# A change to a kernel

A Trainium2 kernel in Tile. Each change is traced through the code before it is run; then its result is given, and at the end why.

## The inputs

From the reference program:

~~~python
D_MODEL = 1024
BATCH = 1
SEQ = 256
DEPTH = 2
N_MIXERS = 3
SSD_EXPAND = 2
SSD_D_INNER = SSD_EXPAND * D_MODEL
SSD_HEADDIM = 64
SSD_N_HEADS = SSD_D_INNER // SSD_HEADDIM
SSD_N_GROUPS = 4
SSD_HEADS_PER_GROUP = SSD_N_HEADS // SSD_N_GROUPS
SSD_D_STATE = 128
SSD_CONV_WIDTH = 4
SSD_CHUNK = 128
SSD_CONV_DIM = SSD_D_INNER + 2 * SSD_N_GROUPS * SSD_D_STATE
SSD_IN_DIM = SSD_D_INNER + SSD_CONV_DIM + SSD_N_HEADS
MOBA_HEAD_DIM = 64
MOBA_N_HEADS = D_MODEL // MOBA_HEAD_DIM
MOBA_BLOCK = 256
MOBA_TOPK = 3
MOBA_Q_BLOCK = 128
CONV_KERNEL = 31
PEER_N_KEYS = 128
PEER_N_EXPERTS = PEER_N_KEYS * PEER_N_KEYS
PEER_HEADS = 8
PEER_TOPK = 16
PEER_QUERY_DIM = 256
PEER_HALF = PEER_QUERY_DIM // 2
PEER_TOKEN_BLOCK = 128
PLE_DIM = 256
LN_EPS = 1e-5
DEEPNORM_ALPHA = (2 * DEPTH) ** 0.25
DEEPNORM_BETA = (8 * DEPTH) ** -0.25
kernel_name = 'hybrid_ssd_moba_conformer_peer_deepnorm'
~~~

The reference program's inputs, by name, type and shape:

~~~text
x: float32 [1, 256, 1024]
p: float32 [2, 1, 256, 256]
ssd_w_in: float32 [1, 1024, 5152]
ssd_conv_w: float32 [1, 4, 3072]
ssd_conv_b: float32 [1, 3072]
ssd_dt_bias: float32 [1, 32]
ssd_a_log: float32 [1, 32]
ssd_d: float32 [1, 32]
ssd_norm_g: float32 [1, 2048]
ssd_w_out: float32 [1, 2048, 1024]
moba_w_qkv: float32 [1, 1024, 3072]
moba_w_out: float32 [1, 1024, 1024]
conv_w_pw1: float32 [0, 1024, 2048]
conv_b_pw1: float32 [0, 2048]
conv_w_dw: float32 [0, 31, 1024]
conv_b_dw: float32 [0, 1024]
conv_ln_g: float32 [0, 1024]
conv_ln_b: float32 [0, 1024]
conv_w_pw2: float32 [0, 1024, 1024]
peer_w_q: float32 [2, 1024, 2048]
peer_sub_keys: float32 [2, 8, 2, 128, 128]
peer_u: float32 [2, 16384, 1024]
peer_v: float32 [2, 16384, 1024]
ln_mix_g: float32 [2, 1024]
ln_mix_b: float32 [2, 1024]
ln_ffn_g: float32 [2, 1024]
ln_ffn_b: float32 [2, 1024]
ple_w_gate: float32 [2, 1024, 1024]
ple_w_proj: float32 [2, 256, 1024]
~~~

## The kernel

This version passes the check below. Parts that the changes do not touch are left out, as marked.

~~~python
from contextlib import ExitStack
import concourse.bass as bass
import concourse.tile as tile
from concourse import mybir
from concourse._compat import with_exitstack
F32 = mybir.dt.float32
F32R = mybir.dt.float32r
F16 = mybir.dt.float16
U32 = mybir.dt.uint32
AF = mybir.ActivationFunctionType
OP = mybir.AluOpType
AX = mybir.AxisListType.X
PSUM = bass.MemoryType.PSUM
DRAM = bass.MemoryType.DRAM
P = 128
T = 256
D = 1024
KD = D // P
LN_EPS = 1e-5
ALPHA = (2 * 2) ** 0.25
NEG = -1e30
PLAIN = range(6)
TAIL = 5
TURNS = (126, 127, 1, 2)
ORDER = (0, 4, 1, 5, 2, 6, 3, 7)
SPLIT = ((0, 0), (0, 1), (1, 0))
C_IDENT, C_IOTA, C_TRI, C_ALIBI, C_END = 0, 128, 256, 384, 896
P_CONVW, P_CONVB, P_D, P_NG, P_LN, P_ALOG, P_DTB, P_END = 0, 96, 120, 136, 152, 216, 248, 280
class Pace:
    def __init__(self, tc):
        self.tc = tc
        self.marks = ()
    def weave(self, main, side):
        done = 0
        for i, m in enumerate(main):
            m()
            want = len(side) * (i + 1) // len(main)
            with self.after(self.marks):
                while done < want:
                    if side[done]:
                        side[done]()
                    done += 1
    def after(self, marks):
        stack = ExitStack()
        for ins in marks:
            stack.enter_context(self.tc.issue_after(ins))
        return stack
class Net:
    def __init__(self, ctx, tc, dram):
        self.tc, self.nc, self.dram = tc, tc.nc, dram
        nc = self.nc
        pool = lambda name, **kw: ctx.enter_context(tc.tile_pool(name=name, bufs=1, **kw))
        self.const = pool("const")
        self.state = pool("state")
        self.stream = pool("stream")
        self.ps = pool("ps", space=PSUM)
        self.scratch = pool("scratch", space=DRAM)
        self.uid = 0
        self.pace = Pace(tc)
        self.weave = self.pace.weave
        self.after = self.pace.after
        self.xT = self.state.tile([P, 2, KD, T], F32R, name="xT")
        self.norm_marks = {}
        self.x_m = self.scratch.tile([P, 2, D], F32, name="x_m")
        self.x_d = [self.scratch.tile([P, 2, D], F32, name=f"x_d{i}") for i in range(2)]
        self.pp_d = [self.scratch.tile([P, 2, D], F32, name=f"pp_d{i}") for i in range(2)]
    def constants(self, pool):
        nc = self.nc
        self.ident = self.const.tile([P, P], F32, name="ident")
        nc.sync.dma_start(self.ident, self.dram["consts"][:, C_IDENT:C_IOTA])
        self.params = pool.tile([P, P_END], F32, name="params")
        nc.sync.dma_start(self.params, self.dram["params"])
        self.mhalf = self.const.tile([P, 2], F32, name="mhalf")
        nc.vector.memset(self.mhalf, -0.5)
    def iotas(self, pool):
        c = pool.tile([P, P], F32, tag="bn", bufs=1, name="iota_c")
        self.nc.sync.dma_start(c, self.dram["consts"][:, C_IOTA:C_TRI])
        self.iota = self.const.tile([P, P], F16, name="iota")
        self.nc.scalar.copy(self.iota, c)
    def name(self, s):
        self.uid += 1
        return f"{s}_{self.uid}"
    def mm(self):
        return self.ps.tile([P, 512], F32, tag="mm", bufs=2, name=self.name("mm"))
    def acc(self):
        return self.ps.tile([P, 512], F32, tag="acc", bufs=4, name=self.name("acc"))
    def accs(self):
        return [[self.acc() for _ in range(2)] for _ in range(2)]
    def aux(self):
        return self.ps.tile([P, 512], F32, tag="aux", bufs=2, name=self.name("aux"))
    def raw(self):
        return self.stream.tile([P, 1024], F32, tag="raw", bufs=4, name=self.name("raw"))
    def split(self, hi, lo, src):
        a = self.nc.scalar.copy(hi, src)
        b = self.nc.vector.tensor_tensor(lo, src, hi.bitcast(F32), op=OP.subtract)
        return a.ins, b.ins
    def chunk(self, src, w=1024, parts=1, hl=None, after=()):
        raw = self.raw()
        if hl is None:
            hl = self.stream.tile([P, 2, 1024], F32R, tag="hl", bufs=4, name=self.name("hl"))
        n = w // parts
        for k in range(parts):
            r = slice(k * n, (k + 1) * n)
            dma = self.nc.sync.dma_start(raw[:, r], src[:, r])
            with self.after(after):
                hi, lo = self.split(hl[:, 0, r], hl[:, 1, r], raw[:, r])
            self.pace.marks = (dma.ins, hi, lo)
        return hl
    def plain(self, src):
        raw = self.raw()
        dma = self.nc.sync.dma_start(raw, src)
        self.pace.marks = (dma.ins,)
        return raw
    def mm3(self, out, lhs, rhs, start, stop):
        for i, (a, b) in enumerate(SPLIT):
            self.last_mm = self.nc.tensor.matmul(out, lhs(a), rhs(b), start=start and i == 0, stop=stop and i == 2).ins
    def stationary(self, out, hl, m=P, ks=range(KD)):
        for k in ks:
            self.mm3(out, lambda a: hl[:, a, k * m:(k + 1) * m], lambda b: self.xT[:, b, k, :],
                     k == 0, k == KD - 1)
    def halves(self, out, hl, ks=range(KD)):
        o = out.rearrange("p (b t) -> p b t", b=2)
        for k in ks:
            c = slice(k * P, (k + 1) * P)
            self.nc.tensor.matmul(o, hl[:, 0, c], self.xT[:, :, k, :], start=k == 0, stop=False)
            self.nc.tensor.matmul(out[:, :T], hl[:, 1, c], self.xT[:, 0, k, :], start=False, stop=k == KD - 1)
    def moving(self, out, hl, xk, first, last, c=slice(0, 512)):
        for k in range(2):
            self.mm3(out, lambda a: xk(a, k), lambda b: hl[:, b, k * 512 + c.start:k * 512 + c.stop],
                     first and k == 0, last and k == 1)
    def xk(self, kp, tb):
        return lambda a, k: self.xT[:, a, 2 * kp + k, tb * P:(tb + 1) * P]
    def load_xT(self, j):
        raw = self.xT32[:, 2 * j:2 * j + 2, :].rearrange("p k t -> p (k t)")
        self.nc.sync.dma_start(raw, self.dram["xT"][j])
        f = lambda a: self.xT[:, a, 2 * j:2 * j + 2, :].rearrange("p k t -> p (k t)")
        self.split(f(0), f(1), raw)
    def load_gb(self, gb, which):
        src = self.dram["ln"][which].rearrange("(o j) d -> o j d", o=1).to_broadcast([P, 2, D])
        self.nc.sync.dma_start(gb, src)
    def turn(self, x, tb, h):
        pt = self.mm().rearrange("p (k t) -> p k t", k=4)
        for k in range(4):
            self.nc.tensor.transpose(pt[:, k], x[:, tb, (4 * h + k) * P:(4 * h + k + 1) * P], self.ident)
        d = lambda a: self.xT[:, a, 4 * h:4 * h + 4, tb * P:(tb + 1) * P]
        return self.split(d(0), d(1), pt)[1]
    def ln_sums(self, tb, acc, x, dump, pool, scales=None):
        nc = self.nc
        sm = pool.tile([P, 6], F32, tag="ln_s", bufs=2, name=self.name("ln_s"))
        for h in range(2):
            v = x[:, tb, h * 512:(h + 1) * 512]
            a, scale, b = (v, ALPHA, acc[h]) if scales is None else (acc[h], scales[:, tb:tb + 1], v)
            nc.vector.scalar_tensor_tensor(v, a, scale, b, op0=OP.mult, op1=OP.add, accum_out=sm[:, h:h + 1])
        mean, neg, var = sm[:, 2:3], sm[:, 3:4], sm[:, 4:5]
        nc.vector.tensor_scalar(neg, sm[:, 0:1], sm[:, 1:2], -1.0 / D, op0=OP.add, op1=OP.mult)
        nc.vector.tensor_scalar(mean, sm[:, 0:1], sm[:, 1:2], 1.0 / D, op0=OP.add, op1=OP.mult)
        square = nc.scalar.activation(dump, x[:, tb, :], AF.Square, bias=neg, accum_out=var).ins
        return mean, var, square
    def ln_scale(self, tb, sums, x, gb, junks, keep=None, turns=True):
        nc = self.nc
        mean, var, square = sums
        junk = junks[:, tb]
        for h in range(2):
            c = slice(h * 512, (h + 1) * 512)
            nc.vector.scalar_tensor_tensor(junk[:, c], x[:, tb, c], mean, gb[:, 0, c], op0=OP.subtract, op1=OP.mult)
        nc.vector.tensor_scalar(var, var, 1.0 / D, LN_EPS, op0=OP.mult, op1=OP.add)
        nc.gpsimd.tensor_tensor(var, var, self.mhalf[:, :1], op=OP.pow)
        for h in range(2):
            c = slice(h * 512, (h + 1) * 512)
            last = nc.vector.scalar_tensor_tensor(x[:, tb, c], junk[:, c], var, gb[:, 1, c], op0=OP.mult, op1=OP.add).ins
            if turns:
                last = self.turn(x, tb, h)
# ... lines 173 to 175 left out
    def layer_norm(self, tb, acc, x, gb, junks, dump, pool):
        self.ln_scale(tb, self.ln_sums(tb, acc, x, dump, pool), x, gb, junks, turns=False)
    def ple_load(self, i, pool):
        self.pT = pool.tile([P, 2, 2, T], F32R, tag="ce", bufs=4, name="pT")
        raw = self.raw()[:, :512]
        self.nc.sync.dma_start(raw, self.dram["pT"][i])
        f = lambda a: self.pT[:, a].rearrange("p k t -> p (k t)")
        self.split(f(0), f(1), raw)
        tile = lambda: pool.tile([P, 2, 1024], F32R, tag="ac", bufs=4, name=self.name("ppw"))
        self.ppw = [self.chunk(self.dram["w_pp"][i, h], hl=tile()) for h in range(2)]
    def end_mixer(self, i, accs, x, gb, dump, pool, last, lhs, scales=None):
        for tb in range(2):
            for n, (h, kp, hl, tbs) in enumerate(last):
                if tb not in tbs:
                    continue
                final = not any(h == q[0] for q in last[n + 1:])
                first = scales is not None and not any(h == q[0] for q in last[:n])
                self.moving(accs[tb][h], hl, lhs(kp, tb), first, final)
        junks = pool.tile([P, 2, D], F32, tag="nhl", bufs=2, name="junks")
        sums = [self.ln_sums(tb, accs[tb], x, dump, pool, scales) for tb in range(2)]
        self.ln_scale(0, sums[0], x, gb, junks, self.x_d[i])
        self.pr = pool.tile([P, 2, D], F32, tag="ac", bufs=4, name="pr")
        def project(tb, h):
            pp = self.aux() if h == 0 else self.acc()
            self.moving(pp, self.ppw[h], lambda a, k: self.pT[:, a, k, tb * P:(tb + 1) * P], True, True)
            c = slice(h * 512, (h + 1) * 512)
            self.nc.scalar.copy(self.pr[:, tb, c], pp)
            self.nc.sync.dma_start(self.pp_d[i][:, tb, c], self.pr[:, tb, c])
        for tb, h in ((0, 0), (1, 0), (0, 1)):
            project(tb, h)
        self.ln_scale(1, sums[1], x, gb, junks, self.x_d[i], turns=False)
        self.turn(x, 1, 0)
        project(1, 1)
        last = self.turn(x, 1, 1)
        self.norm_marks[1] = self.norm_marks[1][:1] + (last,)
    def ssd(self):
        nc, dram = self.nc, self.dram
        with self.tc.tile_pool(name="ssd", bufs=1) as pool:
            self.pool = pool
            self.xT32 = pool.tile([P, KD, T], F32, name="xT32")
            w_dt = pool.tile([P, 256], F32, name="w_dt")
            nc.sync.dma_start(w_dt, dram["w_dt"])
            self.load_xT(0)
            for j in range(1, 4):
                self.load_xT(j)
            self.first = self.chunk(dram["w_xbc"][16])
            self.constants(pool)
            self.ones = pool.tile([P, P], F32, name="ones")
            nc.vector.memset(self.ones, 1.0)
            self.tri = pool.tile([P, P], F32, name="tri")
            nc.sync.dma_start(self.tri, dram["consts"][:, C_TRI:C_ALIBI])
            x = pool.tile([P, 2, D], F32, name="xn")
            self.grp, self.zs, self.ns, self.ys, self.ac, self.ce, self.sq, self.rs = ({} for _ in range(8))
            self.last = []
            ins = [self.ssd_in(g) for g in range(4)]
            zs = [self.ssd_z(g) for g in range(4)]
            ssm = [self.ssd_mix(g) for g in range(4)]
            norm = [self.ssd_norm(g) for g in range(4)]
            out = [self.ssd_out(g, x) for g in range(4)]
            seg = [[lambda g=g, c=c, k=k: self.ssd_seg(g, c, slice(4 * k, 4 * k + 4)) for c in range(2) for k in range(2)]
                   for g in range(4)]
            decay = self.ssd_decay(pool, w_dt)
            self.weave(ins[0], decay)
            rows = [lambda g=g: self.ssd_rows(g) for g in range(4)]
            self.weave(ins[1], [lambda: self.iotas(pool)] + rows[:2] + seg[0] + rows[2:] + seg[1])
            exp = [lambda g=g: self.ssd_exp(g) for g in range(4)]
            self.weave(zs[0] + zs[1], seg[2] + exp[:1] + seg[3] + ssm[0][:7] + exp[1:] + ssm[0][7:])
            self.ssd_silu(0)
            self.ssd_silu(1)
            def load():
                nc.sync.dma_start(x, dram["x"].rearrange("(b p) d -> p b d", p=P))
                for tb in range(2):
                    nc.scalar.activation(x[:, tb], x[:, tb], AF.Copy, scale=ALPHA)
            def roots():
                pq = self.aux()
                with self.after((self.last_mm,)):
                    self.ssd_sums(3, pq)
                self.ssd_root(3, pq)
            self.weave(ins[2] + out[0], norm[0] + ssm[1][:4] + [load] + ssm[1][4:])
            self.weave(ins[3] + zs[2], norm[1] + ssm[2])
            self.ssd_silu(2)
            gb = pool.tile([P, 2, D], F32, tag="ac", bufs=4, name="gb")
            self.weave(zs[3], [lambda: self.load_gb(gb, 0), lambda: self.ple_load(0, pool)])
            self.ssd_silu(3)
            self.weave(out[1], norm[2] + ssm[3])
            self.weave(out[2], norm[3] + [roots])
            self.weave(out[3], [])
            dump = pool.tile([P, D], F32, tag="y", bufs=2, name="dump")
            self.end_mixer(0, self.oacc, x, gb, dump, pool, self.last,
                           lambda kp, tb: lambda a, k: self.ns[3][:, a, 2 * kp + k, tb * P:(tb + 1) * P], self.rs[3])
    def ssd_decay(self, pool, w):
        nc, prm = self.nc, self.params
        t = lambda shape, name: pool.tile(shape, F32, name=name)
        pd = self.mm()
        for k in range(KD):
            nc.tensor.matmul(pd[:32, :T], w[:, 32 * k:32 * k + 32], self.xT32[:, k, :], start=k == 0, stop=k == KD - 1)
        tmp = pool.tile([P, 4, 2, 32], F32, name="dt_tmp")
        x, e, s, s2 = (tmp[:, k] for k in range(4))
        ax, q = s2, e
        V, S = nc.vector, nc.scalar
        ea = t([P, 32], "ea")
        self.dt = t([P, 2, 32], "dt_n")
        self.acum = t([P, 2, 32], "acum")
        self.dtd = t([P, 32], "dtd")
        dta = t([P, 2, 32], "dta")
        rows = t([32, T], "acum_r")
        def start():
            V.tensor_copy(rows, pd[:32, :T])
            pt = self.aux()[:, :64].rearrange("p (c h) -> p c h", c=2)
            for c in range(2):
                nc.tensor.transpose(pt[:, c, :], rows[:, c * P:(c + 1) * P], self.ident[:32, :32])
            V.tensor_tensor(x, pt, prm[:, None, P_DTB:P_END].to_broadcast([P, 2, 32]), op=OP.add)
            V.scalar_tensor_tensor(ax, x, -1.0, x, op0=OP.mult, op1=OP.max)
            S.activation(e, ax, AF.Exp, scale=-1.0)
            S.activation(ea, prm[:, P_ALOG:P_DTB], AF.Exp)
        def series():
            V.tensor_scalar(s, e, 2.0, None, op0=OP.add)
            V.reciprocal(s, s)
            V.tensor_tensor(s, s, e, op=OP.mult)
            V.tensor_tensor(s2, s, s, op=OP.mult)
            V.tensor_scalar(q, s2, 1.0 / 19, None, op0=OP.mult)
        def horner(k):
            V.scalar_tensor_tensor(q, q, 1.0 / (2 * k + 1), s2, op0=OP.add, op1=OP.mult)
        def softplus():
            V.scalar_tensor_tensor(q, q, 1.0, s, op0=OP.add, op1=OP.mult)
            V.tensor_scalar(x, x, 0.0, None, op0=OP.max)
            V.scalar_tensor_tensor(self.dt, q, 2.0, x, op0=OP.mult, op1=OP.add)
            V.scalar_tensor_tensor(dta, self.dt, -1.0, ea[:, None, :].to_broadcast([P, 2, 32]), op0=OP.mult, op1=OP.mult)
        def sums():
            pr = self.aux()
            for c in range(2):
                nc.tensor.matmul(pr[:32, c * P:(c + 1) * P], dta[:, c, :], self.tri, start=True, stop=True)
            V.tensor_copy(rows, pr[:32, :T])
            self.rows = self.scratch.tile([32, T], F32, name="rows_d")
            nc.sync.dma_start(self.rows, rows)
            pa = self.aux()
            nc.tensor.matmul(pa[:, :64], self.tri, dta.rearrange("p c h -> p (c h)"), start=True, stop=True)
            nc.tensor.matmul(pa[:, 64:96], self.ones, dta[:, 0, :], start=True, stop=True)
            V.tensor_copy(self.acum, pa[:, :64].rearrange("p (c h) -> p c h", c=2))
            V.tensor_tensor(self.dtd, pa[:, 64:96], self.acum[:, 0, :], op=OP.subtract)
        return [start, None, series] + [lambda k=k: horner(k) for k in range(8, 0, -1)] + [softplus, sums]
    def tl(self, shape, tag, bufs, dt=F32):
        return self.pool.tile(shape, dt, tag=tag, bufs=bufs, name=self.name(tag))
    def conv(self, dst, hl, c):
        nc, prm = self.nc, self.params
        pc = self.mm()
        self.stationary(pc[:, :T], hl)
        raw = self.tl([P, T], "cv_raw", 2)
        y = self.tl([P, T], "cv_y", 2)
        w = lambda k: prm[:, P_CONVW + 4 * c + k:P_CONVW + 4 * c + k + 1]
        nc.scalar.copy(raw, pc[:, :T])
        nc.scalar.activation(y, pc[:, :T], AF.Identity, bias=prm[:, P_CONVB + c:P_CONVB + c + 1], scale=w(3))
        for k in range(3):
            d = 3 - k
            nc.vector.scalar_tensor_tensor(y[:, d:], raw[:, :T - d], w(k), y[:, d:], op0=OP.mult, op1=OP.add)
        self.last_silu = nc.scalar.activation(dst, y, AF.Silu).ins
    def ssd_in(self, g):
        def step(j):
            if j == 0:
                self.grp[g] = (self.tl([P, T], "bf", 2), self.tl([P, T], "cf", 2), self.tl([P, 4, T], "xs", 2))
            b, c, xs = self.grp[g]
            n, dst = ((16 + g, b), (20 + g, c))[j] if j < 2 else (4 * g + j - 2, xs[:, j - 2, :])
            self.conv(dst, self.first if g + j == 0 else self.chunk(self.dram["w_xbc"][n]), n)
        return [lambda j=j: step(j) for j in range(6)]
    def ssd_z(self, g):
        def step(j):
            if j == 0:
                self.zs[g] = self.tl([P, 4, T], "z", 2)
            pz = self.mm()
            if 4 * g + j in PLAIN:
                raw = self.plain(self.dram["w_z"][4 * g + j])
                for k in range(KD):
                    self.nc.tensor.matmul(pz[:, :T], raw[:, k * P:(k + 1) * P], self.xT32[:, k, :],
                                          start=k == 0, stop=k == KD - 1)
            else:
                self.stationary(pz[:, :T], self.chunk(self.dram["w_z"][4 * g + j]))
            self.nc.scalar.copy(self.zs[g][:, j, :], pz[:, :T])
        return [lambda j=j: step(j) for j in range(4)]
    def ssd_silu(self, g):
        with self.after((self.last_exp,)):
            self.nc.scalar.activation(self.zs[g], self.zs[g], AF.Silu)
    def ssd_rows(self, g):
        ac = self.ac[g] = self.tl([P, 8, 2, P], "ac", 4)
        self.nc.sync.dma_start(ac, self.rows[8 * g:8 * g + 8].rearrange("(o h) (c l) -> o h c l", o=1, c=2)
                               .to_broadcast([P, 8, 2, P]))
        self.ce[g] = self.tl([P, 8, P], "ce", 4)
    def ssd_seg(self, g, c, hs):
        nc, ac = self.nc, self.ac[g]
        if c == 1:
            nc.scalar.copy(self.ce[g][:, hs, :], ac[:, hs, 1, :])
        for h in range(hs.start, hs.stop):
            v, b = ac[:, h, c, :], self.acum[:, c, 8 * g + h:8 * g + h + 1]
            nc.vector.tensor_scalar(v, v, b, 0.0, op0=OP.subtract, op1=OP.min)
    def ssd_exp(self, g):
        nc, ac = self.nc, self.ac[g]
        with self.after((self.last_silu,)):
            if g == 0:
                nc.scalar.activation(self.dtd, self.dtd, AF.Exp)
            nc.scalar.activation(self.ce[g], self.ce[g], AF.Exp)
            self.last_exp = nc.scalar.activation(ac, ac, AF.Exp).ins
        if g == 0:
            nc.vector.tensor_tensor(self.dtd, self.dtd, self.dt[:, 0, :], op=OP.mult)
    def ssd_mix(self, g):
        nc, prm = self.nc, self.params
        hs = slice(8 * g, 8 * g + 8)
        v = {}
        def turn(px, c):
            for j in range(4):
                nc.tensor.transpose(px[:, j * P:(j + 1) * P], v["xs"][:, j, c * P:(c + 1) * P], self.ident)
        def scaled(px, tag, bufs, factor):
            x = self.tl([P, 8, 64], tag, bufs)
            nc.vector.tensor_tensor(x, px.rearrange("p (h q) -> p h q", h=8), factor.to_broadcast([P, 8, 64]), op=OP.mult)
            return x
        def enter():
            v["bf"], v["cf"], v["xs"] = self.grp[g]
            p, px = self.aux(), self.aux()
            with self.after((self.last_mm,)):
                for c in range(2):
                    sl = slice(c * P, (c + 1) * P)
                    nc.tensor.matmul(p[:, sl], v["bf"][:, sl], v["cf"][:, sl], start=True, stop=True)
                nc.tensor.transpose(p[:, T:T + P], v["bf"][:, :P], self.ident)
                if g:
                    self.ssd_sums(g - 1, p[:, 384:388])
                turn(px, 0)
            if g:
                self.ssd_root(g - 1, p[:, 384:388])
            v["bn"] = self.tl([P, P], "bn", 1)
            nc.scalar.copy(v["bn"], p[:, T:T + P])
            v["xe"] = scaled(px, "xe", 1, self.dtd[:, hs, None])
            v["x", 0] = scaled(px, "xd", 4, self.dt[:, 0, hs, None])
            v["cb"] = self.tl([P, 2, P], "cbm", 2)
            nc.vector.tensor_tensor(v["cb"], p[:, :T].rearrange("p (c l) -> p c l", c=2),
                                    self.tri[:, None, :].to_broadcast([P, 2, P]), op=OP.mult)
        def weights(c):
            e = self.ac[g][:, :, c, :]
            nc.vector.tensor_tensor(e, e, v["cb"][:, c:c + 1, :].to_broadcast([P, 8, P]), op=OP.mult)
        def carry():
            px, pst = self.aux(), self.aux()
            with self.after((self.last_mm,)):
                nc.tensor.matmul(pst, v["bn"], v["xe"].rearrange("p h q -> p (h q)"), start=True, stop=True)
                turn(px, 1)
            v["x", 1] = scaled(px, "xd", 4, self.dt[:, 1, hs, None])
            v["st"] = self.tl([P, 512], "st", 2)
            nc.scalar.copy(v["st"], pst)
        def decayed():
            ce = self.ce[g]
            nc.vector.tensor_tensor(ce, ce, v["cf"][:, None, P:].to_broadcast([P, 8, P]), op=OP.mult)
        def heads():
            y = self.ys[g] = self.tl([P, 4, T], "y", 2)
            py = [self.aux().rearrange("p (j c l) -> p j c l", j=2, c=2) for _ in range(2)]
            lanes = lambda j: [(2 * j + k, py[j // 2][64 * k:64 * k + 64, j % 2]) for k in range(2)]
            with self.after((self.last_mm,)):
                for j in range(4):
                    for c in range(2):
                        for h, o in lanes(j):
                            nc.tensor.matmul(o[:, c], v["x", c][:, h, :], self.ac[g][:, h, c, :], start=True, stop=c == 0)
                    for h, o in lanes(j):
                        nc.tensor.matmul(o[:, 1], v["st"][:, 64 * h:64 * h + 64], self.ce[g][:, h, :], start=False, stop=True)
            for j in range(4):
                nc.vector.scalar_tensor_tensor(y[:, j, :], v["xs"][:, j, :], prm[:, P_D + 4 * g + j:P_D + 4 * g + j + 1],
                                               py[j // 2][:, j % 2].rearrange("p c l -> p (c l)"), op0=OP.mult, op1=OP.add)
        return [enter, lambda: weights(0), None, carry, lambda: weights(1), decayed, None, heads]
    def ssd_norm(self, g):
        nc, prm = self.nc, self.params
        def gate(j):
            y = self.ys[g][:, j, :]
            nc.vector.tensor_tensor(y, y, self.zs[g][:, j, :], op=OP.mult)
            if j == 0:
                self.ns[g] = self.tl([P, 2, 4, T], "nhl", 2, F32R)
                self.sq[g] = self.tl([P, T], "sq", 2)
                nc.scalar.activation(self.sq[g], y, AF.Square)
            else:
                t = self.tl([P, T], "sqt", 2)
                nc.scalar.activation(t, y, AF.Square)
                nc.gpsimd.tensor_tensor(self.sq[g], self.sq[g], t, op=OP.add)
            n, gain = self.ns[g], prm[:, P_NG + 4 * g + j:P_NG + 4 * g + j + 1]
            hi = n[:, 0, j, :]
            nc.scalar.activation(hi, y, AF.Identity, scale=gain)
            nc.vector.scalar_tensor_tensor(n[:, 1, j, :], y, gain, hi.bitcast(F32), op0=OP.mult, op1=OP.subtract)
        return [lambda j=j: gate(j) for j in range(4)]
    def ssd_sums(self, g, pq):
        for tb in range(2):
            self.nc.tensor.matmul(pq[:, 2 * tb:2 * tb + 2], self.sq[g][:, tb * P:(tb + 1) * P], self.ones[:, :2],
                                  start=True, stop=True)
    def ssd_root(self, g, pq):
        nc = self.nc
        rs = self.rs[g] = self.tl([P, 2], "rs", 2)
        nc.vector.tensor_scalar(rs, pq[:, 0:4:2], 1.0 / 512, LN_EPS, op0=OP.mult, op1=OP.add)
        nc.gpsimd.tensor_tensor(rs, rs, self.mhalf, op=OP.pow)
    def ssd_out(self, g, x):
        def step(kp, h):
            hl = self.chunk(self.dram["w_so"][(2 * g + kp) * 2 + h])
            if kp + h == 0:
                self.oacc = self.accs()
            if g == 3:
                self.last.append((h, kp, hl, (0, 1)))
                return
            for tb in range(2):
                acc = self.oacc[tb][h]
                self.moving(acc, hl, lambda a, k: self.ns[g][:, a, 2 * kp + k, tb * P:(tb + 1) * P], kp == 0, kp == 1)
                if kp:
                    v = x[:, tb, h * 512:(h + 1) * 512]
                    self.nc.vector.scalar_tensor_tensor(v, acc, self.rs[g][:, tb:tb + 1], v, op0=OP.mult, op1=OP.add)
        return [lambda kp=kp, h=h: step(kp, h) for kp in range(2) for h in range(2)]
    def value_head(self):
        acc = [self.acc() for _ in range(2)]
        hls = [self.chunk(self.dram["w_v"][kp], after=self.norm_marks[1]) for kp in range(4)]
        for kp in range(4):
            self.moving(acc[0], hls[kp], self.xk(kp, 0), kp == 0, kp == 3)
        self.head = (acc, hls)
    def moba(self):
        nc, dram = self.nc, self.dram
        with self.tc.tile_pool(name="moba", bufs=1) as pool:
            self.pool = pool
            alibi = pool.tile([P, 2, T], F32, name="alibi")
            v = pool.tile([P, 2, D], F32, name="v")
            ks = {}
            def value(h):
# ... lines 494 to 503 left out
                for tb in range(2):
                    nc.scalar.copy(v[:, tb, h * 512:(h + 1) * 512], acc[tb])
            qs = {}
            halves = (range(KD // 2), range(KD // 2, KD))
            def project(into, n):
                p, hl = self.mm(), self.chunk(dram["w_qk"][n])
                def half(i):
                    self.halves(p, hl, halves[i])
                    if i:
                        t, low = self.tl([P, T], "qk"[n % 2], 2), self.tl([P, T], "low", 2)
                        into[n // 2] = t
                        nc.scalar.copy(low, p[:, T:])
                        nc.vector.tensor_tensor(t, p[:, :T], low, op=OP.add)
                return half
# ... lines 518 to 521 left out
            def softmax(j, psc):
                lg, mx, sm = self.tl([P, 2, 2, T], "lg", 2), self.tl([P, 2, 2], "mx", 2), self.tl([P, 2, 2], "sm", 2)
                for h2 in range(2):
                    slope = 2.0 ** (-8.0 * (2 * j + h2 + 1) / 16)
                    for tb in range(2):
                        w = (tb + 1) * P
                        src = psc[h2][:, (T, 0)[tb]:(T, 0)[tb] + w]
                        nc.vector.scalar_tensor_tensor(lg[:, h2, tb, :w], alibi[:, tb, :w], 8.0 * slope, src,
                                                       op0=OP.mult, op1=OP.add)
                for h2 in range(2):
# ... lines 532 to 540 left out
                for tb in range(2):
                    l = lg[:, :, tb, :(tb + 1) * P]
                    nc.vector.tensor_tensor(l, l, sm[:, :, tb, None].to_broadcast([P, 2, (tb + 1) * P]), op=OP.mult)
                probs[j] = lg
            def meet(vj, sj):
# ... lines 546 to 548 left out
                with self.after((self.last_mm,)):
                    if pt:
                        for n, (tb, sb) in enumerate(((0, 0), (1, 0), (1, 1))):
                            for h2 in range(2):
                                cs = slice(vj * P + 64 * h2, vj * P + 64 * h2 + 64)
                                ins = nc.tensor.matmul(banks[tb][64 * h2:64 * h2 + 64, 384:], v[:, sb, cs], pt[h2][:, n],
                                                       start=sb == 0, stop=sb == tb)
                    if sj is not None:
                        for tb in range(2):
                            w = (tb + 1) * P
                            for h2 in range(2):
                                r = slice(64 * h2, 64 * h2 + 64)
                                ins = nc.tensor.matmul(banks[h2][:, (T, 0)[tb]:(T, 0)[tb] + w], qs[sj][r, tb * P:w],
                                                       ks[sj][r, :w], start=True, stop=True)
                if pt:
# ... lines 564 to 566 left out
                    for tb in range(2):
                        c = slice(tb * P, tb * P + P)
                        self.split(a[:, 0, vj % 2, c], a[:, 1, vj % 2, c], banks[tb][:, 384:])
                if sj is not None:
                    softmax(sj, banks)
                return (ins.ins,)
            def turns(j):
                lg = probs[j]
                pt = [self.aux()[:, :384].rearrange("p (b t) -> p b t", b=3) for _ in range(2)]
                with self.after((self.last_mm,)):
                    for h2 in range(2):
                        for b, (tb, sb) in enumerate(((0, 0), (1, 0), (1, 1))):
                            ins = nc.tensor.transpose(pt[h2][:, b, :], lg[:, h2, tb, sb * P:(sb + 1) * P], self.ident)
                probs[j] = {}
                for h2 in range(2):
                    probs[j][h2] = self.tl([P, 3, P], "pt", 3)
                    nc.scalar.copy(probs[j][h2], pt[h2])
                return (ins.ins,)
            lhs = lambda kp, tb: lambda a, k: at[kp][:, a, k, tb * P:(tb + 1) * P]
            outs = {}
            def out(kp, h, tbs=(0, 1)):
                if (kp, h) not in outs:
                    outs[kp, h] = self.chunk(dram["w_mo"][kp * 2 + h])
                for tb in tbs:
                    self.moving(oacc[tb][h], outs[kp, h], lhs(kp, tb), kp == 0, False)
            value(0)
            with self.after(self.pace.marks):
# ... lines 594 to 609 left out
            for j in range(8):
# ... lines 611 to 634 left out
                if j == 4:
                    gb = pool.tile([P, 2, D], F32, tag="ac", bufs=4, name="gb")
                    with self.after(self.pace.marks):
                        self.load_gb(gb, 2)
                        x = pool.tile([P, 2, D], F32, name="x")
# ... lines 640 to 644 left out
            dump = pool.tile([P, D], F32, tag="lg", bufs=2, name="dump")
            self.end_mixer(1, oacc, x, gb, dump, pool, last, lhs)
    def peer(self, i):
        nc, dram = self.nc, self.dram
        with self.tc.tile_pool(name=f"peer{i}", bufs=1) as pool:
# ... lines 650 to 658 left out
            def query(hc):
# ... lines 660 to 663 left out
                if hc < 4:
                    with self.after(self.pace.marks[:1]):
                        c = slice(4 * hc * P, (4 * hc + 4) * P)
                        nc.sync.dma_start(keys.rearrange("p c n -> p (c n)")[:, c], dram["keys"][i][:, c])
                qs[hc] = s2[:, 2048 + 256 * (hc % 4):2304 + 256 * (hc % 4)]
                low = s2[:, 3072 + 256 * (hc % 4):3328 + 256 * (hc % 4)]
                nc.scalar.copy(low, pq[:, T:])
                nc.vector.tensor_tensor(qs[hc], pq[:, :T], low, op=OP.add)
            def score(hc):
                q = qs[hc]
                pss = self.aux()[:, :T].rearrange("p (b n) -> p b n", b=2)
                for tb in range(2):
                    nc.tensor.matmul(pss[:, tb], q[:, tb * P:(tb + 1) * P], keys[:, hc, :], start=True, stop=True)
                nc.scalar.copy(sc[:, :, hc, :], pss)
            ofs = [4096]
            def small(*shape, dt=F32):
                n = 1
                for d in shape:
                    n *= d
                v = s3[:, ofs[0]:ofs[0] + n]
                ofs[0] += n
                if dt != F32:
                    v = v.bitcast(dt)
                names = "abc"[:len(shape)]
                return v.rearrange(f"p ({' '.join(names)}) -> p {' '.join(names)}",
                                   **{n: d for n, d in zip(names, shape)})
# ... lines 690 to 702 left out
            ranks = small(64).bitcast(F16).rearrange("p (i k) -> p i k", k=8)
            route.append(lambda: nc.scalar.copy(ranks, self.iota[:, :16, None].to_broadcast([P, 16, 8])))
            def top16(src, vals, idx):
                nc.vector.max(vals[:, :8], src)
                nc.vector.max_index(idx[:, :8], vals[:, :8], src)
                nc.vector.match_replace(out=src, in_to_replace=vals[:, :8], in_values=src, imm_value=-3e38)
                nc.vector.max(vals[:, 8:], src)
                nc.vector.max_index(idx[:, 8:], vals[:, 8:], src)
            def combine(tb):
                nc.vector.tensor_copy(if16[tb], i16[tb])
                v = v16[tb].rearrange("p (h c) k -> p h c k", c=2)
                cand = sc[:, tb].rearrange("p c n -> p (c n)").rearrange("p (h i j) -> p h i j", h=8, i=16)
                nc.vector.tensor_tensor(cand, v[:, :, 0, :, None].to_broadcast([P, 8, 16, 16]),
                                        v[:, :, 1, None, :].to_broadcast([P, 8, 16, 16]), op=OP.add)
            def gates(tb):
                b, m = best[tb], mx[tb]
                nc.vector.tensor_scalar(pij[tb], pos[tb], 4, None, op0=OP.logical_shift_right)
                nc.vector.tensor_copy(ph16[tb][:, 0], pij[tb])
                nc.vector.tensor_scalar(pij[tb], pos[tb], 15, None, op0=OP.bitwise_and)
                nc.vector.tensor_copy(ph16[tb][:, 1], pij[tb])
                nc.vector.tensor_copy(m, b[:, :, 0:1])
                nc.vector.tensor_tensor(b, b, m.to_broadcast([P, 8, 16]), op=OP.subtract)
                nc.scalar.activation(b, b, AF.Exp)
                nc.vector.tensor_reduce(m, b, AX, OP.add)
                nc.vector.reciprocal(m, m)
                nc.vector.tensor_tensor(b, b, m.to_broadcast([P, 8, 16]), op=OP.mult)
            def lookup(tb, c):
                dead = sc[:, tb].rearrange("p c n -> p (c n)").bitcast(F16)
                eq, rep = (dead[:, 2048 * k:2048 * k + 2048].rearrange("p (n i k) -> p n i k", n=16, i=16) for k in range(2))
                ix = if16[tb].rearrange("p (h c) k -> p h c k", c=2)[:, :, c, :, None]
                for k in range(2):
                    nc.scalar.copy(rep[:, k::2], ix.to_broadcast([P, 8, 16, 8]))
                ps = ph16[tb][:, c].rearrange("p h (a k) -> p (h a) k", a=2)
                nc.vector.tensor_tensor(eq, ranks[:, None].to_broadcast([P, 16, 16, 8]),
                                        ps[:, :, None, :].to_broadcast([P, 16, 16, 8]), op=OP.is_equal)
                nc.vector.tensor_tensor(eq, eq, rep, op=OP.mult)
                for w in (8, 4, 2):
# ... lines 740 to 742 left out
            def turn(tb):
                pt = self.aux()[:, :384].rearrange("p (b t) -> p b t", b=3)
                f = lambda a: a.rearrange("p h k -> p (h k)")
                nc.tensor.transpose(pt[:, 0], f(sel[tb][:, 0]), self.ident)
                nc.tensor.transpose(pt[:, 1], f(sel[tb][:, 1]), self.ident)
                nc.tensor.transpose(pt[:, 2], f(best[tb]), self.ident)
                ts = slice(tb * P, (tb + 1) * P)
                twin = lambda a: a[:, :, None].to_broadcast([P, P, 2])
                nc.scalar.copy(i1T[:, ts], twin(pt[:, 0]))
                nc.scalar.copy(i2T[:, ts], twin(pt[:, 1]))
                nc.scalar.activation(g2[:, 0, ts], twin(pt[:, 2]), AF.Copy, scale=4096.0)
                nc.vector.scalar_tensor_tensor(g2[:, 1, ts], twin(pt[:, 2]), 4096.0, g2[:, 0, ts], op0=OP.mult, op1=OP.subtract)
            for hc in range(16):
                for tb in range(2):
# ... lines 757 to 770 left out
            def gelu(e):
                x = act[e // 32][:, e % 32:e % 32 + 4, :].rearrange("p e t -> p (e t)")
                nc.scalar.activation(x, x, AF.Gelu_apprx_tanh)
            def expert_in(e):
# ... lines 775 to 779 left out
                self.halves(pe, self.chunk(dram["u"][i, e]))
                nc.scalar.copy(act[e // 32][:, e % 32, :], pe[:, :T])
                copied = nc.scalar.copy(cur["low"][:, e % 2, :], pe[:, T:]).ins
                if e % 2:
                    both = act[e // 32][:, e % 32 - 1:e % 32 + 1, :]
# ... lines 785 to 789 left out
            def pairs(a):
                return a.rearrange("p t (n j) -> p t n j", j=2)
            def pick(half, tg):
                ts = slice(8 * tg, 8 * tg + 8)
                twins = lambda r, n: r[:, ts, None, :].to_broadcast([P, 8, n // 2, 2])
                every = lambda r, n: r.rearrange("p (n j) -> p n j", j=2)[:, None].to_broadcast([P, 8, n // 2, 2])
                oh2 = tl([P, 8, P], F16, "oh2", 4)
                nc.vector.tensor_tensor(pairs(oh2), every(self.iota, P), twins(i2T, P), op=OP.is_equal)
# ... lines 798 to 804 left out
            def spread(tgs):
                for n, tg in enumerate(tgs):
                    oh2, a2 = gw[tg]
                    pg = gw[tg] = (self.aux if n < 2 else self.mm)().rearrange("p (t e) -> p t e", t=8)
                    for t in range(8):
                        for k in range(2):
                            nc.tensor.matmul(pg[:, t, :], oh2[:, t], a2[:, k, t], start=k == 0, stop=k == 1)
            def weigh(half, tg):
                ts = slice(8 * tg, 8 * tg + 8)
                pg = gw.pop(tg)
                for a in range(2):
                    v = act[2 * half + a][:, :, ts]
                    nc.vector.scalar_tensor_tensor(v, pg[:, :, 32 * a:32 * a + 32].rearrange("p t e -> p e t"),
                                                   2.0 ** -12, v, op0=OP.mult, op1=OP.mult)
            def gating(half):
                steps = []
                for tg in range(0, 32, 4):
                    steps += [lambda k=k: pick(half, k) for k in range(tg, tg + 4)]
                    steps += [lambda tg=tg: spread(range(tg, tg + 4)), None]
                    steps += [lambda k=k: weigh(half, k) for k in range(tg, tg + 4)]
                return steps
            accs = []
            def expert_load(e, w=None, hl=None):
                w = tl([P, 2, T], F32R, "w", 3) if w is None else w
                self.split(w[:, 0, :], w[:, 1, :], act[e // 32][:, e % 32, :])
                return w, self.chunk(dram["v"][i, e], hl=hl)
            def expert_out(e, w, hl, tb):
                for h in range(2):
                    self.mm3(accs[tb][h], lambda a: w[:, a, tb * P:(tb + 1) * P],
                             lambda b: hl[:, b, h * 512:(h + 1) * 512], e == 0, e == 127)
            def expert(e):
                w, hl = expert_load(e)
                for tb in range(2):
                    expert_out(e, w, hl, tb)
# ... lines 839 to 845 left out
            first, second = gating(0), gating(1)
            self.weave([lambda e=e: expert_in(e) for e in range(2, 72)], route)
            self.weave([lambda e=e: expert_in(e) for e in range(72, 128)], first)
            accs += self.accs()
            second.insert(3, lambda: gelu(124))
            self.weave([lambda e=e: expert(e) for e in range(62)], second)
            self.weave([lambda e=e: expert(e) for e in range(62, 90)], [])
            res = tl([P, 4, 2, D], F32, "act1")
            x, gb0, gb1, pp = (res[:, k] for k in range(4))
# ... lines 855 to 858 left out
            def gate_load(n, tiles):
                pgw[divmod(n, 4)] = self.chunk(dram["w_pg"][i, n], hl=tiles[:, n % 4])
            self.weave([lambda e=e: expert(e) for e in range(90, 97)], [])
            tail = range(128 - TAIL, 128)
            wide = [tl([P, 4, 2, 1024], F32R, f"act{k}") for k in (0, 2)]
            self.weave([lambda e=e: expert(e) for e in range(97, 128 - TAIL)],
                       [lambda n=n: gate_load(n, wide[n // 4]) for n in ORDER[:12 - TAIL]])
            spare = [("w", 3)] * 3 + [("oh2", 4)] * 2 + [("a2", 4)] * 2
# ... lines 867 to 884 left out
            self.layer_norm(1, accs[1], x, gb0, gb1, junk[:, 0, 0], pool)
            def project(pg, tb, h, kps, c=slice(0, 512)):
                for kp in kps:
                    self.moving(pg[:, c], pgw[h, kp], self.xk(kp, tb), kp == 0, kp == 3, c)
            def gate(pg, tb, h, c=slice(0, 512)):
                gt = junk[:, 1, tb, h * 512 + c.start:h * 512 + c.stop]
                c, q = slice(h * 512 + c.start, h * 512 + c.stop), c
                nc.scalar.activation(gt, pg[:, q], AF.Sigmoid)
                nc.vector.tensor_tensor(gt, gt, pp[:, tb, c], op=OP.mult)
                nc.vector.tensor_tensor(x[:, tb, c], x[:, tb, c], gt, op=OP.add)
                if i == 1:
                    nc.sync.dma_start(dram["out"][tb * P:(tb + 1) * P, c], x[:, tb, c])
                else:
                    nc.sync.dma_start(self.x_m[:, tb, c], x[:, tb, c])
# ... lines 899 to 909 left out
            if i == 1:
                for q, c in ((pg[1], slice(0, 256)), (self.acc(), slice(256, 512))):
                    project(q, 1, 1, range(4), c)
                    gate(q, 1, 1, c)
# ... lines 914 to 921 left out
    def run(self):
        self.ssd()
        self.peer(0)
        self.moba()
        self.peer(1)
@with_exitstack
def hybrid_trunk(ctx: ExitStack, tc: tile.TileContext, **dram):
    Net(ctx, tc, dram).run()
def layout(inp):
# ... lines 931 to 933 left out
    def cols(w):
        k, n = w.shape
        return c(w.reshape(k // P, P, n // P, P).transpose(2, 1, 0, 3).reshape(n // P, P, k // P * P))
    def tiles(w, k_outer):
        k, n = w.shape
        t = w.reshape(k // 256, 2, P, n // 512, 512)
        t = t.transpose(0, 3, 2, 1, 4) if k_outer else t.transpose(3, 0, 2, 1, 4)
        return c(t.reshape(-1, P, 1024))
    def rowsT(a):
        t, k = a.shape
        return a.T.reshape(k // P, P, t).transpose(1, 0, 2)
# ... lines 945 to 947 left out
    out = {"x": c(x)}
    out["xT"] = c(rowsT(x).reshape(P, 4, 2 * T).transpose(1, 0, 2))
    out["w_z"] = cols(w_in[:, :2048])
    out["w_xbc"] = cols(w_in[:, 2048:5120])
    out["w_dt"] = c(w_in[:, 5120:].reshape(KD, P, 32).transpose(1, 0, 2).reshape(P, 256))
    out["w_so"] = tiles(f(inp["ssd_w_out"])[0], True)
    qk = np.stack([cols(qkv[:, :D]), cols(qkv[:, D:2 * D])], axis=1)
    out["w_qk"] = c(qk.reshape(16, P, 1024))
    out["w_v"] = tiles(qkv[:, 2 * D:], False)
    out["w_mo"] = tiles(f(inp["moba_w_out"])[0], True)
    out["w_q"] = np.stack([cols(f(inp["peer_w_q"])[i]) for i in range(2)])
    out["keys"] = c(f(inp["peer_sub_keys"]).reshape(2, 16, P, P).transpose(0, 3, 1, 2).reshape(2, P, 2048))
    u = f(inp["peer_u"]).reshape(2, P, P, KD, P)
    out["u"] = c(u.transpose(0, 1, 4, 3, 2).reshape(2, P, P, 1024))
    out["v"] = c(f(inp["peer_v"]).reshape(2, P, P, 1024))
    out["w_pg"] = np.stack([tiles(f(inp["ple_w_gate"])[i], False) for i in range(2)])
    out["w_pp"] = np.stack([tiles(f(inp["ple_w_proj"])[i], False) for i in range(2)])
    out["pT"] = np.stack([rowsT(f(inp["p"])[i, 0]).reshape(P, 512) for i in range(2)])
    lns = [(f(inp[f"ln_{k}_g"])[i], f(inp[f"ln_{k}_b"])[i]) for i in range(2) for k in ("mix", "ffn")]
# ... lines 967 to 985 left out
def kernel(**inputs):
    import concourse.bacc as bacc
    from concourse.bass_utils import run_bass_kernel_spmd
    data = layout(inputs)
    nc = bacc.Bacc("TRN2", target_bir_lowering=False, num_devices=1, dynamic_dma_scratch_size=4096)
    arrays, args = {}, {}
    for name, a in data.items():
        arrays[f"in_{name}"] = a
        args[name] = nc.dram_tensor(f"in_{name}", a.shape, mybir.dt.from_np(a.dtype), kind="ExternalInput").ap()
    args["out"] = nc.dram_tensor("out_0", (T, D), F32, kind="ExternalOutput").ap()
# ... lines 996 to 1000 left out
~~~

## The check

Each version is built for the chip and then run in the instruction-level simulator with its race detector on. The run must end, and the outputs must be finite and agree with the reference within bounds. A version can fail by a data race, a semaphore race, a deadlock, NaN or inf, wrong values, a read of memory that it has not written, or a refusal by the build. The simulator fills memory that was never written with NaN and refuses most reads of bytes that still belong to an earlier tile. Tile gives a tile its slot at its first write; tiles of one tag take their slots in the order in which the code first writes them, while other ready work may be reordered; a deadlock over slots is found when the kernel is built. The race detector takes semaphore waits and drains, with what follows from them, as order. Queue order serves between TensorE's matmuls and transposes, except in the row-tile case below; on another engine it does not order a compute instruction's write after an earlier compute instruction's read, whatever the distance. It also counts as data races, when nothing orders them, two engines on one PSUM bank and 32-partition quadrant, reads included; two matmuls from different row tiles of one tiling mode into one bank and quadrant; and two Pool instructions in which different Q7 cores both read or both write the same 16 partitions, the cores being counted from each operand's start partition. A wait on an engine's compute instruction covers its earlier compute instructions. Most reads of SBUF or PSUM bytes last written under another tensor's name are refused, padding included.

## Change 1, to the kernel above

~~~diff
--- before.py
+++ after.py
@@ -19,7 +19,7 @@
 LN_EPS = 1e-5
 ALPHA = (2 * 2) ** 0.25
 NEG = -1e30
-PLAIN = range(6)
+PLAIN = range(2)
 TAIL = 5
 TURNS = (126, 127, 1, 2)
 ORDER = (0, 4, 1, 5, 2, 6, 3, 7)
@@ -232,14 +232,16 @@
             ssm = [self.ssd_mix(g) for g in range(4)]
             norm = [self.ssd_norm(g) for g in range(4)]
             out = [self.ssd_out(g, x) for g in range(4)]
-            seg = [[lambda g=g, c=c, k=k: self.ssd_seg(g, c, slice(4 * k, 4 * k + 4)) for c in range(2) for k in range(2)]
-                   for g in range(4)]
+            seg = [[lambda g=g, c=c: self.ssd_seg(g, c) for c in range(2)] for g in range(4)]
             decay = self.ssd_decay(pool, w_dt)
             self.weave(ins[0], decay)
             rows = [lambda g=g: self.ssd_rows(g) for g in range(4)]
             self.weave(ins[1], [lambda: self.iotas(pool)] + rows[:2] + seg[0] + rows[2:] + seg[1])
             exp = [lambda g=g: self.ssd_exp(g) for g in range(4)]
-            self.weave(zs[0] + zs[1], seg[2] + exp[:1] + seg[3] + ssm[0][:7] + exp[1:] + ssm[0][7:])
+            for z, side in zip(zs[0] + zs[1], (seg[2][:1], seg[2][1:] + seg[3][:1], seg[3][1:], exp[:1] + ssm[0][:1],
+                                               ssm[0][1:2] + exp[1:2], ssm[0][3:4] + exp[2:3], ssm[0][4:6] + exp[3:],
+                                               ssm[0][7:])):
+                self.weave([z], side)
             self.ssd_silu(0)
             self.ssd_silu(1)
             def load():
@@ -359,13 +361,11 @@
         self.nc.sync.dma_start(ac, self.rows[8 * g:8 * g + 8].rearrange("(o h) (c l) -> o h c l", o=1, c=2)
                                .to_broadcast([P, 8, 2, P]))
         self.ce[g] = self.tl([P, 8, P], "ce", 4)
-    def ssd_seg(self, g, c, hs):
-        nc, ac = self.nc, self.ac[g]
+    def ssd_seg(self, g, c):
+        nc, v = self.nc, self.ac[g][:, :, c, :]
         if c == 1:
-            nc.scalar.copy(self.ce[g][:, hs, :], ac[:, hs, 1, :])
-        for h in range(hs.start, hs.stop):
-            v, b = ac[:, h, c, :], self.acum[:, c, 8 * g + h:8 * g + h + 1]
-            nc.vector.tensor_scalar(v, v, b, 0.0, op0=OP.subtract, op1=OP.min)
+            nc.scalar.copy(self.ce[g], v)
+        nc.vector.tensor_tensor(v, v, self.acum[:, c, 8 * g:8 * g + 8, None].to_broadcast([P, 8, P]), op=OP.subtract)
     def ssd_exp(self, g):
         nc, ac = self.nc, self.ac[g]
         with self.after((self.last_silu,)):
@@ -408,7 +408,8 @@
                                     self.tri[:, None, :].to_broadcast([P, 2, P]), op=OP.mult)
         def weights(c):
             e = self.ac[g][:, :, c, :]
-            nc.vector.tensor_tensor(e, e, v["cb"][:, c:c + 1, :].to_broadcast([P, 8, P]), op=OP.mult)
+            nc.vector.scalar_tensor_tensor(e, e, 1.0, v["cb"][:, c:c + 1, :].to_broadcast([P, 8, P]),
+                                           op0=OP.min, op1=OP.mult)
         def carry():
             px, pst = self.aux(), self.aux()
             with self.after((self.last_mm,)):
~~~

### Trace

1. The diff, hunk by hunk.
- Hunk 1: `PLAIN` goes from `range(6)` to `range(2)`. z columns 2 to 5 move from `plain` with fp32 matmuls on `xT32` to `chunk` with `stationary`. This touches tags `raw` (4 slots), `hl` (4 slots) and `mm`.
- Hunk 2a: `seg[g]` becomes two steps, one per chunk c, each over all 8 heads.
- Hunk 2b: the weave of `zs[0] + zs[1]` becomes eight one-step weaves with hand-picked side lists, which moves `seg`, `exp` and `ssm[0]` steps.
- Hunk 3: `ssd_seg` copies all of `ac[g][:, :, 1, :]` into `ce[g]` and subtracts a broadcast `acum` with one `tensor_tensor`. The `min` with 0.0 is removed.
- Hunk 4: `weights` becomes `scalar_tensor_tensor`, computing min(e, 1.0) times `cb`.

2. Hunk 1, values. `w_z` is `cols(w_in[:, :2048])`, 1024 columns per index with k-major blocks of 128. `stationary` slices `hl[:, a, k*128:(k+1)*128]`, the blocks that `raw[:, k * P:(k + 1) * P]` took on the plain path. Its right operand `xT` is filled by `split` in `load_xT` from the same `xT32` bytes. The three products hi·hi, hi·lo, lo·hi omit only lo·lo. The first matmul carries `start` (k == 0, i == 0) into its own `mm` bank, so the accumulation group is opened properly.

3. Hunk 1, slots. Can the four extra `hl` tiles block? Each is written by `split` and, outside `split`, read only by the 24 matmuls of its own z step. `self.first` is consumed by `ins[0]` step 0. The `raw` tile is freed after the split. Nothing holds a slot across steps, so no cycle forms. For z steps 2 to 5, `pace.marks` now has three entries (DMA, ScalarE copy, VectorE subtract), all traced before the side steps, so these edges point backward in program order.

4. Hunk 2a. The side list for `ins[1]` has 1 + 2 + 2 + 2 + 2 = 9 entries over 6 steps, and `want` runs 1, 3, 4, 6, 7, 9. The order is iotas, rows0, rows1, seg0(c0), seg0(c1), rows2, rows3, seg1(c0), seg1(c1). Each `ac[g]` is created and loaded before its seg. Four `ac` tiles fill 4 slots and four `ce` tiles fill 4 slots. `acum` is written by `sums`, the last step of `decay`, in the earlier weave.

5. Hunk 2b, coverage. With `main` of length 1, `want = len(side)`, so every entry runs.
- z0: seg2(c0)
- z1: seg2(c1), seg3(c0)
- z2: seg3(c1)
- z3: exp0, enter
- z4: weights(0), exp1
- z5: carry, exp2
- z6: weights(1), decayed, exp3
- z7: heads

The skipped indices 2 and 6 of `ssm[0]` are `None`. All four exps follow their segs. `exp0` exponentiates `dtd` and multiplies it by `dt` before `enter` reads `self.dtd[:, hs, None]`. `exp3` sets `last_exp` before `ssd_silu(0)`. `ce` tiles are first written in order 0, 1, 2, 3. The program order is complete and consistent.

6. Hunk 2b, `last_mm`. `enter` runs after z3, which now goes through `mm3`, so `self.after((self.last_mm,))` names z3's final matmul, already traced. `enter`, `carry` and `heads` each take two `aux` banks of 2 slots, and each pair is freed by readers in the same step, for example `scaled(px, ...)` and the copy into `st`.

7. Hunk 3, operands and order. `v` is [128, 8, 128] fp32 with head step 256 elements. The second input is [128, 8, 128] with last step 0. Both lie in SBUF and start at partition 0, the same quadrant, and the operation is in place on an identical pattern. For g = 3 the slice `acum[:, c, 24:32]` ends at the tile's 32 columns. `ce[g]` is [128, 8, 128] and is fully written by the ScalarE copy. The VectorE subtract overwrites what that copy reads, a write after read between engines on one tile, which Tile guards with a semaphore.

8. Hunk 3, the removed clamp. What does `Exp` receive? `ac[p, h, c, l]` holds the cumulative sum at position l, broadcast over partitions, and `acum[p, c, h]` holds it at position p. `dta = dt * -1.0 * ea` is non-positive, since `dt` is a softplus and `ea` an exponential, so the cumulative sum falls along the chunk.
- l ≥ p: the difference is ≤ 0 and the exponential lies in [0, 1].
- l < p: the difference is the sum of `dt * ea` over p − l positions, and it is positive.
- p = 1, l = 0: one term.
- p = 64, l = 0: 64 terms.
- p = 127, l = 0: 127 terms.

The old `op1=OP.min` with 0.0 turned all positive entries into 0. Now `nc.scalar.activation(ac, ac, AF.Exp)` takes them as they are.

9. Does that overflow? The largest fp32 is about 3.4e38, whose logarithm is 88.7. At p = 127, l = 0 the input passes 88.7 once the mean of `dt * ea` for one head exceeds 88.7 / 127 = 0.70. The draws of `A_log` and `dt_bias` are in `setup_inputs`, which is not printed. For scale, a head with `ea` = 10 and mean `dt` = 0.1 gives 127, and a head with `ea` = 1 and softplus(0) = 0.69 gives about 88. There are 32 heads × 2 chunks = 64 chances, and one suffices. The need for a clamp in both versions shows only that positive entries exist, not how large they are. With ordinary SSD parameters the largest head passes the limit, so a non-finite value in `ac` after `ssd_exp` is likely. What the chip's `Exp` returns for a finite input above the range the Trainium skill does not say precisely; the true value is not representable in fp32.

10. Hunk 4. The operands are legal: two SBUF tensor inputs at partition 0, an fp32 immediate, 3-D patterns. For finite entries min(exp(d), 1) equals exp(min(d, 0)), and `cb` carries the `tri` mask. An inf entry gives min(inf, 1.0) = 1.0, and 1.0 × 0 = 0, so no NaN arises and the matmuls in `heads` read finite weights. Both chunks pass through `weights` before `heads`. The output can therefore be right, yet the inf is stored in `ac` from `ssd_exp` until `weights` reads it; for groups 1 to 3 that spans several weaves.

11. The other two exponentials. `ce` holds the unsubtracted cumulative sums, which are ≤ 0. `dtd` is the chunk total minus the running sum, also ≤ 0 up to rounding. Neither overflows.

12. Weighing. No race, slot cycle, unwritten read or illegal operand was found, and SBUF use is unchanged. One fault stands: the clamp moved from before `Exp` to after it, so entries of `ac` with l < p overflow whenever a head decays by more than 88.7 over a chunk. This depends on the data and not on the schedule, and it first occurs in the `exp` steps of the z loop. The version passes only if the drawn decay stays under that bound, or if an inf that `OP.min` later removes goes uncounted. The failure class covers inf on the way, so the forecast is a non-finite value at the `Exp` of `ac`.

Verdict before the run: it produces NaN or inf (chance of passing: 40 in 100).

### Result

The version produced NaN or inf.

~~~text
NonfiniteError: dt.float32@ac_51_470_set:[[2048, 128], [1, 2048]]_acted has 2907 nonfinite elements, 1.1089324951171875%
~~~

## Trying a fix

Steps 8 and 9 found this fault: the message names an `ac` tile after the activation, `[2048, 128]` by `[1, 2048]`, so 2907 of 262144 exponentials (1.1089 percent) overflowed. The clamp has to precede `Exp`; `ssd_seg` can apply it once per chunk.

~~~diff
--- before.py
+++ after.py
@@ -367,4 +367,5 @@
             nc.scalar.copy(self.ce[g], v)
         nc.vector.tensor_tensor(v, v, self.acum[:, c, 8 * g:8 * g + 8, None].to_broadcast([P, 8, P]), op=OP.subtract)
+        nc.vector.tensor_scalar(v, v, 0.0, None, op0=OP.min)
     def ssd_exp(self, g):
         nc, ac = self.nc, self.ac[g]
~~~

Every entry of `ac` is at most 0 when `Exp` reads it, so the result lies in [0, 1]. The later minimum with 1.0 changes nothing that matters. The patch adds eight in-place VectorE instructions, one per group and chunk, and no tile, so slots and space stay as they were. The remaining risk is a later fault, in the rearranged z loop for instance, that the stop at `ac` hid; a pass is likely. Chance of passing: 90 in 100.

The patched version passed the check.

The pass confirms that clamping before `Exp` is enough in the simulator; the patched version was not run on a chip. It cures the fault: every input of that `Exp` is now at most 0. The fused clamp in `weights` becomes redundant but stays, and each call of `ssd_seg` issues two VectorE instructions where change 1 had one. By the code, one `min` over `ac[g]` ahead of its `Exp` in `ssd_exp` would serve too; that was not run. Changed `PLAIN` and the regrouped side lists passed together, neither tested alone.

## Why change 1 failed

A later `min` and mask can repair an overflowed exponential, but the check asks for a finite output at the activation itself, as the message shows, and stops before `weights` runs. The passing kernel has the same `Exp` line; `op1=OP.min` with 0.0 in `ssd_seg` protected it there.

By the code, min(inf, 1.0) is 1.0 and the `tri` mask in `cb` zeroes those entries, so likely only the checker objects. This was not run on a chip.

The trace in hindsight. Step 8 found the cause and step 9 its bound, 88.7 / 127 = 0.70 per position, though with assumed magnitudes, since `setup_inputs` is not printed. The failing run settles both doubts of step 12: the drawn decay passes the bound, and an inf that `OP.min` would later remove is counted. Step 9 also leaves open what the chip's `Exp` returns above its range; the Trainium skill's page "ScalarE activation tables" says that a finite input at or above a function's high threshold is evaluated by the high saturation cubic, whose coefficients are table data. Step 10's finite output from an inf was not run, since in the patched version no such inf arises. Steps 2, 3, 5, 6 and 7, on the new `PLAIN`, the z schedule and the broadcast subtract, are borne out together by the pass of the patched version, which keeps those lines.

To carry over. When a change moves a clamp from before `Exp` to after it, bound the largest input over all entries, those that a later mask discards included, and compare it with 88.7. The check stops on a non-finite activation output even where a later `min` would remove it.
